# A change to a kernel

A Trainium2 kernel in Tile for eight cores. Each change is traced through the code before it is run; then its result is given, and at the end why.

## The inputs

From the reference program:

~~~python
D_MODEL = 2048
BATCH = 1
SEQ = 256
DEPTH = 2
DEC_BATCH = 1
DEC_SEQ = 512
PAST_LEN = 128
HEAD_DIM = 64
N_HEADS_TOTAL = D_MODEL // HEAD_DIM
H_C = N_HEADS_TOTAL // 4
H_A = (N_HEADS_TOTAL - H_C) // 2
H_B = N_HEADS_TOTAL - H_C - H_A
KV_A = H_A // 4
KV_B = H_B // 4
KV_C = H_C // 4
C_PATTERNS = ((128, 1), (512, 4), (2048, 16))
N_C_GROUPS = len(C_PATTERNS)
D_MIX = (H_A + H_B + H_C) * HEAD_DIM
BLOCK = 128
WIN_A = 128
GRID_W = 64
ROPE_THETA = 10000.0
T5_BUCKETS = 32
T5_MAX_DISTANCE = 1024
N_BIAS_HEADS = H_A + N_C_GROUPS * H_C
RMS_EPS = 1e-6
NEG_INF = -1e30
SPLIT_SIZES = (
    H_A * HEAD_DIM, KV_A * HEAD_DIM, KV_A * HEAD_DIM, H_A * HEAD_DIM,
    H_B * HEAD_DIM, KV_B * HEAD_DIM, KV_B * HEAD_DIM, H_B * HEAD_DIM,
    N_C_GROUPS * H_C * HEAD_DIM, N_C_GROUPS * KV_C * HEAD_DIM, N_C_GROUPS * KV_C * HEAD_DIM, H_C * HEAD_DIM,
)
D_IN_PROJ = sum(SPLIT_SIZES)
kernel_name = "hybrid_parallel_group_encoder"
_drawn_inputs = setup_float32
def setup_float32(seed: int = 0) -> dict:
    key = jax.random.key(0)
    ks = jax.random.split(key, 13)
    f32 = jnp.float32
    return {
        "x_prompt": jax.random.normal(ks[0], (BATCH, SEQ, D_MODEL), f32),
        "x_sample": jax.random.normal(ks[1], (DEC_BATCH, DEC_SEQ, D_MODEL), f32),
        "ln_g": 1.0 + 0.05 * jax.random.normal(ks[2], (DEPTH, D_MODEL), f32),
        "w_in": jax.random.normal(ks[3], (DEPTH, D_MODEL, D_IN_PROJ), f32) * D_MODEL ** -0.5,
        "q_norm_a": 1.0 + 0.05 * jax.random.normal(ks[4], (DEPTH, HEAD_DIM), f32),
        "k_norm_a": 1.0 + 0.05 * jax.random.normal(ks[5], (DEPTH, HEAD_DIM), f32),
        "sink_a": 0.5 * jax.random.normal(ks[6], (DEPTH, H_A), f32),
        "q_norm_b": 1.0 + 0.05 * jax.random.normal(ks[7], (DEPTH, HEAD_DIM), f32),
        "k_norm_b": 1.0 + 0.05 * jax.random.normal(ks[8], (DEPTH, HEAD_DIM), f32),
        "q_norm_c": 1.0 + 0.05 * jax.random.normal(ks[9], (DEPTH, HEAD_DIM), f32),
        "k_norm_c": 1.0 + 0.05 * jax.random.normal(ks[10], (DEPTH, HEAD_DIM), f32),
        "rel_bias": 0.1 * jax.random.normal(ks[11], (T5_BUCKETS, N_BIAS_HEADS), f32),
        "w_out": jax.random.normal(ks[12], (DEPTH, D_MIX, D_MODEL), f32) * D_MIX ** -0.5,
    }
def setup_float32(seed=0):
    import zlib
    import numpy as np
    out = dict(_drawn_inputs(seed))
    spreads = {}
    factors = {'ln_g': 6.004,
     'q_norm_a': 8.0,
     'k_norm_a': 8.0,
     'sink_a': 8.0,
     'q_norm_b': 8.0,
     'k_norm_b': 8.0,
     'q_norm_c': 8.0,
     'k_norm_c': 8.0,
     'rel_bias': 8.0}
    for name, (base, spread) in spreads.items():
        noise = np.random.default_rng([zlib.crc32(name.encode()), seed]).standard_normal(out[name].shape)
        drawn = base * np.exp(spread * noise) if base else spread * noise
        out[name] = jnp.asarray(drawn.astype(out[name].dtype))
    for name, factor in factors.items():
        out[name] = (out[name] * factor).astype(out[name].dtype)
    return out
def setup_inputs():
    return {k: jnp.asarray(v).astype(jnp.bfloat16) for k, v in setup_float32(0).items()}
~~~

## The kernel

This version passes the check below. Parts that the changes do not touch are left out, as marked.

~~~python
import contextlib
import math
import numpy as np
import ml_dtypes
import concourse.bass as bass
from concourse import mybir
dt = mybir.dt
ALU = mybir.AluOpType
ACTF = mybir.ActivationFunctionType
AX = mybir.AxisListType
F32, F32R, F16, BF = dt.float32, dt.float32r, dt.float16, dt.bfloat16
ALL = [list(range(8))]
EPS = 1e-6
NEG = -1e30
TOK = 768
NCH = 16
S_U2 = 1.0 / 64.0
S_MIX = 1.0 / 16.0
WT = 33
NW = 2 * WT + 1
# ... lines 21 to 36 left out
def _consts():
# ... lines 38 to 68 left out
    fl = np.zeros((8, 128, 8), np.float32)
    for pid in range(8):
        a = 1.0 if pid < 4 else 0.0
        j = pid // 2
        fl[pid, :, 0] = a
        fl[pid, :, 1] = 1 - a
        fl[pid, :, 2] = NEG * (1 - a)
# ... lines 76 to 83 stand in the diff
    bo = np.zeros((128, 128), np.float32)
    bo[:64, :64] = 1 / 64
    bo[64:, 64:] = 1 / 64
    c["bones"] = bo
    return c
def kernel(tc, ins, outs):
    nc = tc.nc
    pid = nc.partition_id()
# ... lines 92 to 94 left out
    rem = within(pid - hi * 4, 0, 3)
# ... lines 96 to 99 left out
    cst = {k: nc.inline_tensor(v, name="cst_" + k) for k, v in _consts().items()}
    cst = {k: (v.ap() if hasattr(v, "ap") and callable(v.ap) else v) for k, v in cst.items()}
    SB = tc.tile_pool(name="sb", bufs=1)
    UP = tc.tile_pool(name="up", bufs=1)
    ST = tc.tile_pool(name="st", bufs=1)
    WK = tc.tile_pool(name="wk", bufs=2)
    PB = tc.tile_pool(name="pb", bufs=5, space=bass.MemoryType.PSUM)
    PX = tc.tile_pool(name="px", bufs=3, space=bass.MemoryType.PSUM)
    DR = tc.tile_pool(name="dr", bufs=1, space=bass.MemoryType.DRAM)
    with SB as sb, UP as up, WK as wk, PB as pb, PX as px, DR as dr, contextlib.ExitStack() as es_:
        st = es_.enter_context(ST)
        nc.scalar.preload_act_table_set("natural_log_exp_and_others")
        id32 = sb.tile([128, 128], F32, name="id32", tag="id32")
        nc.sync.dma_start(out=id32[:], in_=cst["ident"][:, :])
        id16 = sb.tile([128, 128], F16, name="id16", tag="id16")
# ... lines 115 to 122 left out
        for c in range(2):
            t = st.tile([128, 6, 1024], BF, name="xn", tag="xn", bufs=2)
            for b in range(2):
                nc.scalar.dma_start(out=t[b * 64:b * 64 + 64, 0:2, :], in_=XR[0][b][:, :, c * 1024:(c + 1) * 1024])
# ... lines 127 to 140 stand in the diff
        nc.sync.dma_start(out=ohg[:], in_=cst["ohg"][:, :])
        jf = sb.tile([128, 128], BF, name="jf", tag="jf")
        nc.sync.dma_start(out=jf[:], in_=cst["flip"][:, :])
# ... lines 144 to 146 left out
        for i, n in enumerate(("k_norm_a", "k_norm_b", "k_norm_c", "q_norm_a", "q_norm_b", "q_norm_c")):
            nc.gpsimd.dma_start(out=nt[2 * i:2 * i + 2, :].rearrange("l (d p) -> l d p", d=2), in_=ins[n][:, :].unsqueeze(1).to_broadcast([2, 2, 64]))
        nc.gpsimd.dma_start(out=nt[12:14, :], in_=ins["ln_g"][1][bass.ds(pid * 256, 256)].rearrange("(t p) -> t p", p=128))
        pg = px.tile([128, 16], BF, name="pg", tag="aux")
# ... lines 151 to 171 stand in the diff
            for k in range(4):
                kt = c * 4 + k
                ps = px.tile([128, TOK], BF, name="pst", tag="aux")
# ... lines 175 to 180 left out
            for b in range(6):
                junk = wk.tile([128, 512], BF, name="junk", tag="rr")
                if b % 3 == 1:
# ... lines 184 to 189 stand in the diff
            koff = 768 + 1920 * jj + 4608 * hi - 1856 * cj
            voff = 960 + 1920 * jj + 4800 * hi - 1856 * cj
            ko = [within(koff + 64 * x + 64 * x * hi, 0, 6592) for x in range(3)]
            vo = [within(voff + 64 * x + 64 * x * hi, 0, 6592) for x in range(3)]
            qo = ab_base + 192 * rem
            qc = [3840 + 512 * g + 64 * pid for g in range(3)]
# ... lines 196 to 213 left out
            wo = sb.tile([128, 8, 2, 256], BF, name=f"wo{l}", tag="wo")
# ... lines 215 to 220 left out
        TABS = []
        def load_tables():
# ... lines 223 to 231 left out
            tp = sb.tile([128, 28, 64], BF, name="tabp", tag="tabp")
            tg = sb.tile([128, 4, 128], BF, name="tg", tag="tg")
            nc.sync.dma_start(out=tg[:], in_=win(7168 + 256, 128, 4, 128))
            tgp = sb.tile([128, 5, 64], BF, name="tgp", tag="tgp")
            for rl in range(2):
                ps_ = slice((1 - rl) * 64, (1 - rl) * 64 + 64)
# ... lines 238 to 243 stand in the diff
        ones32 = sb.tile([128, 128], F32, name="ones32", tag="ones32")
        nc.vector.memset(ones32[:], 1.0)
# ... lines 246 to 248 left out
        nc.vector.tensor_scalar(out=ones_s[:], in0=ones32[:], scalar1=1.0 / (16 * 2048), scalar2=None, op0=ALU.mult)
        pn = px.tile([128, 14], BF, name="pn", tag="aux")
# ... lines 251 to 278 stand in the diff
            t3 = wk.tile([128, 3], F32, name="t3", tag="tiny3")
            for i, n in enumerate(("ka", "kb", "kc")):
                nc.vector.tensor_scalar(out=t3[:, i:i + 1], in0=nv[n], scalar1=flags[:, 3 + i:4 + i], scalar2=None, op0=ALU.mult)
# ... lines 282 to 285 left out
        def rope_tables(l):
            D = F32 if l == 0 else F16
            m = 1 if l == 0 else 2
            out = []
            for nm, N, gains in (("k", 384, kgain[l]), ("q", TOK, qgain[l])):
                for cs, g in (("cos", 0), ("sin", 1)):
                    if nm == "q" and cs == "sin":
                        P = 64
                    else:
                        P = 128
                    b = wk.tile([128, TOK], F32, name="rtb", tag="w768")
                    if nm == "k":
                        nc.scalar.dma_start(out=b[:, :N], in_=cst[cs][bass.ds(kty, 1), :, bass.ds(half * 384, 384)].rearrange("o p t -> (o p) t"))
                    else:
                        nc.scalar.dma_start(out=b[0:64, :], in_=cst[cs][bass.ds(hi, 1), 0:64, :].rearrange("o p t -> (o p) t"))
# ... lines 301 to 307 stand in the diff
            eb = sb.tile([1, TOK], F32R, name="epsb", tag="epsb")
            epb = sb.tile([128, 1], F32, name="epb", tag="epb")
            nc.vector.memset(epb[:], EPS * s * s)
            rb = sb.tile([128, TOK], F32, name="rb", tag="rb")
# ... lines 312 to 319 left out
            dg = wk.tile([128, 6, 128], F32R, name="dg", tag="sqr")
# ... lines 321 to 330 left out
        late = es_.enter_context(tc.tile_pool(name="late", bufs=1, reuse_waits="tile"))
        xres = sb.tile([128, 2, TOK], F32, name="xres", tag="xres")
        def load_res():
# ... lines 334 to 338 left out
            for t in range(2):
                ps = px.tile([128, TOK], BF, name="pst", tag="aux")
# ... lines 341 to 355 stand in the diff
                lw = lambda kt: wt[:, kt, :]
            if dyn:
# ... lines 358 to 396 stand in the diff
            KD = F32 if l == 0 else F16
            QD = F32R if l == 0 else F16
            ckg, skg, cqg, sqg = rts
            kA = sb.tile([128, 384], KD, name=f"kA{l}", tag="kA")
            kB = sb.tile([64, 384], KD, name=f"kB{l}", tag="kB")
# ... lines 402 to 417 stand in the diff
                nc.tensor.transpose(pv[:, b, 0:128], vA[:, b * 128:(b + 1) * 128], id16[:])
                nc.tensor.transpose(pv[:, b, 128:192], vB[64:128, b * 128:(b + 1) * 128], id16[64:128, 64:128])
# ... lines 420 to 422 left out
            with tc.collective(replica_groups=ALL, shared_outs=[kd[:], vall[:]], sems=1) as cc:
                (sm,) = cc.sems
                n = cc.remote_dma_broadcast_einops(kd[:, 0:128, :], kA[:], remote_sem=sm, repeat="R p c -> S R p c")
# ... lines 426 to 444 stand in the diff
                nc.scalar.activation(out=ge[:], in_=gc[:], func=ACTF.Exp, scale=-1.0)
# ... lines 446 to 455 stand in the diff
                t, p0 = kt[i % 3], (i // 3) * 64
                dst = (t[p0:p0 + 64, :].bitcast(F32) if l == 0 else t[p0:p0 + 64, :]).rearrange("p (h t) -> p h t", h=2)
# ... lines 458 to 461 left out
                nc.sync.dma_start(out=dst, in_=kd[bass.ds(sd, 2), bass.ds(x64, 64), :].rearrange("h r t -> r h t"))
                for h_ in range(2):
# ... lines 464 to 581 stand in the diff
        pall = wk.tile([128, TOK], F32, name="pall", tag="w768")
        with tc.collective(replica_groups=ALL, shared_outs=[u2[:], pall[:]], sems=2) as cc:
            ns = []
            for pi, (c0, c1, mx_) in enumerate(((256, TOK, "mixS"), (0, 256, "mixP"))):
                N = c1 - c0
                u2l = late.tile([128, 2, N], F16, name=f"u2l{pi}", tag=mx_)
                sqs = []
                for t in range(2):
                    acc = pb.tile([128, 512], F32, name="acc", tag="sc")
# ... lines 591 to 601 stand in the diff
                nc.vector.tensor_copy(out=part[:, :N], in_=ps[0:16, :N])
                n = cc.remote_dma_broadcast_einops(u2[:, :, :, c0:c1], u2l[:], remote_sem=cc.sems[pi], repeat="R p a t -> S p R a t")
                n += cc.remote_dma_broadcast_einops(pall[:, c0:c1], part[:, :N], remote_sem=cc.sems[pi], repeat="R p c -> S (R p) c")
                ns.append((n, c0, c1))
            for pi, (n, c0, c1) in enumerate(ns):
                cc.wait_inc(cc.sems[pi], n, acquire=[u2[:, :, :, c0:c1], pall[:, c0:c1]])
# ... lines 608 to 616 left out
        wo, mall = layer(1, u2[:].rearrange("p r a t -> p (r a) t"), weights1, stats1, rts1)
# ... lines 618 to 620 left out
        with tc.collective(replica_groups=ALL, shared_outs=[oall[:]], sems=6) as cc:
            ns = []
            for b in (2, 3, 4, 5, 0, 1):
# ... lines 624 to 632 left out
                n = cc.remote_dma_broadcast_einops(oall[:, :, b, :], xf[:, b, :], remote_sem=cc.sems[b], repeat="R p c -> S p R c")
                ns.append((b, n))
            for b, n in ns:
                cc.wait_inc(cc.sems[b], n, acquire=[oall[:, :, b, :]])
# ... lines 637 to 642 left out
~~~

## The check

Each version is built for the chip and then run in the instruction-level simulator with its race detector on. The run must end, and the outputs must be finite and agree with the reference within bounds. A version can fail by a data race, a semaphore race, a deadlock, NaN or inf, wrong values, a read of memory that it has not written, or a refusal by the build. The simulator fills memory that was never written with NaN and refuses most reads of bytes that still belong to an earlier tile. Tile gives a tile its slot at its first write; tiles of one tag take their slots in the order in which the code first writes them, while other ready work may be reordered; a deadlock over slots is found when the kernel is built.

## Change 1, to the kernel above

~~~diff
--- before.py
+++ after.py
@@ -76,8 +76,9 @@
         fl[pid, :, 3] = 1.0 if j == 0 else 0.0
         fl[pid, :, 4] = 1.0 if j == 1 else 0.0
         fl[pid, :, 5] = 1.0 if j >= 2 else 0.0
-        fl[pid, :, 6] = NEG
-        fl[pid, 0:3, 6] = NEG * a
+        fl[pid, :, 6] = -NEG
+        fl[pid, 0:3, 6] = -NEG * a
+        fl[pid, :, 7] = -a
     c["flags"] = fl
     c["ident"] = np.eye(128, dtype=np.float32)
     c["flip"] = np.eye(128, dtype=np.float32)[::-1].astype(ml_dtypes.bfloat16)
@@ -127,14 +128,14 @@
             for d in range(2):
                 nc.sync.dma_start(out=t[:, 2:6, d * 512:(d + 1) * 512], in_=XR[1][:, :, c * 1024 + d * 512:c * 1024 + (d + 1) * 512])
             xn += [t[:, :, 0:512], t[:, :, 512:1024]]
+        flags = sb.tile([128, 8], F32, name="flags", tag="flags")
+        nc.gpsimd.dma_start(out=flags[:], in_=cst["flags"][bass.ds(pid, 1), :, :].rearrange("o p f -> (o p) f"))
         rbs = sb.tile([34, 6], BF, name="rbs", tag="rbs")
         nc.gpsimd.dma_start(out=rbs[32:34, :], in_=cst["neg"][:, :])
         with nc.allow_non_contiguous_dma(reason="small"):
             nc.gpsimd.dma_start(out=rbs[0:32, 0:3], in_=ins["rel_bias"][:, bass.ds(rem * 3, 3)])
             for g in range(3):
                 nc.gpsimd.dma_start(out=rbs[0:32, 3 + g:4 + g], in_=ins["rel_bias"][:, bass.ds(12 + 8 * g + pid, 1)])
-        flags = sb.tile([128, 8], F32, name="flags", tag="flags")
-        nc.sync.dma_start(out=flags[:], in_=cst["flags"][bass.ds(pid, 1), :, :].rearrange("o p f -> (o p) f"))
         oh = sb.tile([34, 7 * NW], BF, name="oh", tag="kA")
         nc.sync.dma_start(out=oh[:], in_=cst["oh"][:, :])
         ohg = sb.tile([34, 385], BF, name="ohg", tag="kB")
@@ -151,21 +152,6 @@
         nc.tensor.transpose(pg[:], glr[:], idb[0:16, 0:16])
         glf = sb.tile([128, NCH], F32, name="glf", tag="glf")
         nc.vector.tensor_copy(out=glf[:], in_=pg[:])
-        rbf = sb.tile([34, 6], BF, name="rbf", tag="rbf")
-        nc.vector.tensor_scalar(out=rbf[:, 0:3], in0=rbs[:, 0:3], scalar1=flags[0:34, 0:1], scalar2=None, op0=ALU.mult)
-        nc.vector.tensor_copy(out=rbf[:, 3:6], in_=rbs[:, 3:6])
-        ln = sb.tile([4, 7, 256], BF, name="ln", tag="tabp")
-        nc.vector.tensor_scalar(out=ln[:], in0=id32[0:4, 0:1].unsqueeze(2).to_broadcast([4, 7, 256]), scalar1=0.0, scalar2=flags[0:4, 6:7], op0=ALU.mult, op1=ALU.add)
-        gln = sb.tile([2, 6, 256], BF, name="gln", tag="rb")
-        nc.vector.memset(gln[:], NEG)
-        pl = px.tile([4, 7 * NW], F32, name="pl", tag="aux")
-        nc.tensor.matmul(pl[:], rbf[:, 0:4], oh[:], start=True, stop=True)
-        nc.vector.tensor_copy(out=ln[:, :, 127 - WT:128 + WT], in_=pl[:].rearrange("p (d t) -> p d t", t=NW))
-        pl2 = px.tile([2, 385], F32, name="pl2", tag="aux")
-        nc.tensor.matmul(pl2[:], rbf[:, 4:6], ohg[:], start=True, stop=True)
-        nc.vector.tensor_copy(out=gln[:, 1, 63:192], in_=pl2[:, 0:129])
-        nc.vector.tensor_copy(out=gln[:, 4, :], in_=pl2[:, 129:385])
-        LD = dr.tile([4 * 1792 + 1536 + 512], BF, name="lines", tag="lines")
         u1 = up.tile([128, NCH, TOK], F32R, name="u1", tag="u1", offset=0)
         ms4 = sb.tile([128, 6, 4], F32, name="ms4", tag="ms4")
         for c in range(4):
@@ -184,6 +170,21 @@
                     nc.vector.tensor_tensor_reduce(out=junk[:], in0=xn[c][:, b, :], in1=xn[c][:, b, :], scale=1.0, scalar=0.0, op0=ALU.mult, op1=ALU.add, accum_out=ms4[:, b, c:c + 1])
                 else:
                     nc.scalar.activation(out=junk[:], in_=xn[c][:, b, :], func=ACTF.Square, accum_out=ms4[:, b, c:c + 1])
+        rbf = sb.tile([34, 6], BF, name="rbf", tag="rbf")
+        nc.vector.tensor_scalar(out=rbf[:, 0:3], in0=rbs[:, 0:3], scalar1=flags[0:34, 7:8], scalar2=None, op0=ALU.mult)
+        nc.vector.tensor_scalar(out=rbf[:, 3:6], in0=rbs[:, 3:6], scalar1=-1.0, scalar2=None, op0=ALU.mult)
+        ln = sb.tile([4, 7, 256], BF, name="ln", tag="tabp")
+        nc.gpsimd.tensor_scalar(out=ln[:], in0=id32[0:4, 0:1].unsqueeze(2).to_broadcast([4, 7, 256]), scalar1=0.0, scalar2=flags[0:4, 6:7], op0=ALU.mult, op1=ALU.add)
+        gln = sb.tile([2, 6, 256], BF, name="gln", tag="rb")
+        nc.gpsimd.memset(gln[:], -NEG)
+        pl = px.tile([4, 7 * NW], F32, name="pl", tag="aux")
+        nc.tensor.matmul(pl[:], rbf[:, 0:4], oh[:], start=True, stop=True)
+        nc.vector.tensor_copy(out=ln[:, :, 127 - WT:128 + WT], in_=pl[:].rearrange("p (d t) -> p d t", t=NW))
+        pl2 = px.tile([2, 385], F32, name="pl2", tag="aux")
+        nc.tensor.matmul(pl2[:], rbf[:, 4:6], ohg[:], start=True, stop=True)
+        nc.vector.tensor_copy(out=gln[:, 1, 63:192], in_=pl2[:, 0:129])
+        nc.vector.tensor_copy(out=gln[:, 4, :], in_=pl2[:, 129:385])
+        LD = dr.tile([4 * 1792 + 1536 + 512], BF, name="lines", tag="lines")
         w_in, w_out = ins["w_in"], ins["w_out"]
         def load_w(l, hook=None):
             W = w_in[l].rearrange("(t p) c -> p t c", p=128)
@@ -238,6 +239,20 @@
                 nc.sync.dma_start(out=tp[ps_, :, :], in_=win((1 - rl) * 256 + 64, 64, 28, 64))
                 nc.sync.dma_start(out=tgp[ps_, :, :], in_=win(7168 + (1 - rl) * 256 + 64, 64, 5, 64))
             TABS.extend([tab, tp, tg, tgp])
+        def unflip():
+            n = 0
+            for t in TABS:
+                v = t[:].rearrange("p a b -> p (a b)")
+                L = v.shape[1]
+                for a in range(0, L, 512):
+                    b = min(L, a + 512)
+                    ps = px.tile([128, 512], F32, name="uf", tag="aux")
+                    nc.tensor.matmul(ps[:, :b - a], jf[:], v[:, a:b], start=True, stop=True)
+                    if n % 2 == 0:
+                        nc.scalar.copy(out=v[:, a:b], in_=ps[:, :b - a])
+                    else:
+                        nc.vector.tensor_copy(out=v[:, a:b], in_=ps[:, :b - a])
+                    n += 1
         weights = load_w(0, load_tables)
         bones = sb.tile([128, 128], F32R, name="bones", tag="bones")
         nc.vector.tensor_copy(out=bones[:], in_=bo32[:])
@@ -251,28 +266,30 @@
         nc.tensor.transpose(pn[:], nt[:], idb[0:14, 0:14])
         nvf = sb.tile([128, 14], F32, name="nvf", tag="nvf")
         nc.vector.tensor_copy(out=nvf[:], in_=pn[:])
-        with nc.allow_non_contiguous_dma(reason="small"):
-            sinks = []
-            for l in range(2):
-                sk = sb.tile([128, 3], BF, name=f"skb{l}", tag=f"skb{l}")
-                nc.gpsimd.dma_start(out=sk[:], in_=ins["sink_a"][l:l + 1, bass.ds(rem * 3, 3)].to_broadcast([128, 3]))
-                s2 = sb.tile([128, 3], F32, name=f"sk{l}", tag=f"sk{l}")
-                nc.vector.tensor_scalar(out=s2[:], in0=sk[:], scalar1=flags[:, 0:1], scalar2=flags[:, 2:3], op0=ALU.mult, op1=ALU.add)
-                s3 = sb.tile([128, 3], F32, name=f"nsk{l}", tag=f"nsk{l}")
-                nc.vector.tensor_scalar(out=s3[:], in0=s2[:], scalar1=-1.0, scalar2=None, op0=ALU.mult)
-                sinks.append((s2, s3))
-        gl2f = sb.tile([128, 2], F32, name="gl2f", tag="gl2f")
-        nc.vector.tensor_scalar(out=gl2f[:], in0=nvf[:, 12:14], scalar1=S_U2, scalar2=None, op0=ALU.mult)
+        def load_sinks():
+            with nc.allow_non_contiguous_dma(reason="small"):
+                for l in range(2):
+                    sk = sb.tile([128, 3], BF, name=f"skb{l}", tag=f"skb{l}")
+                    nc.gpsimd.dma_start(out=sk[:], in_=ins["sink_a"][l:l + 1, bass.ds(rem * 3, 3)].to_broadcast([128, 3]))
+                    s2 = sb.tile([128, 3], F32, name=f"sk{l}", tag=f"sk{l}")
+                    nc.vector.tensor_scalar(out=s2[:], in0=sk[:], scalar1=flags[:, 0:1], scalar2=flags[:, 2:3], op0=ALU.mult, op1=ALU.add)
+                    s3 = sb.tile([128, 3], F32, name=f"nsk{l}", tag=f"nsk{l}")
+                    nc.vector.tensor_scalar(out=s3[:], in0=s2[:], scalar1=-1.0, scalar2=None, op0=ALU.mult)
+                    sinks.append((s2, s3))
+            gl2f = sb.tile([128, 2], F32, name="gl2f", tag="gl2f")
+            nc.vector.tensor_scalar(out=gl2f[:], in0=nvf[:, 12:14], scalar1=S_U2, scalar2=None, op0=ALU.mult)
+            return gl2f
+        sinks = []
         SWAP = [(i + 16) % 32 for i in range(32)]
         qgain, kgain = [], []
         for l in range(2):
             nv = {n: nvf[:, 2 * i + l:2 * i + l + 1] for i, n in enumerate(("ka", "kb", "kc", "qa", "qb", "qc"))}
             ga = sb.tile([128, 2], F32, name=f"qg{l}", tag=f"qg{l}")
             t1 = wk.tile([128, 2], F32, name="t1", tag="tiny")
-            nc.vector.tensor_scalar(out=t1[0:64, 0:1], in0=nv["qa"][0:64], scalar1=flags[0:64, 0:1], scalar2=0.125, op0=ALU.mult, op1=ALU.mult)
-            nc.vector.tensor_scalar(out=t1[0:64, 1:2], in0=nv["qb"][0:64], scalar1=flags[0:64, 1:2], scalar2=0.125, op0=ALU.mult, op1=ALU.mult)
+            nc.vector.tensor_scalar(out=t1[0:64, 0:1], in0=nv["qa"][0:64], scalar1=flags[0:64, 0:1], scalar2=-0.125, op0=ALU.mult, op1=ALU.mult)
+            nc.vector.tensor_scalar(out=t1[0:64, 1:2], in0=nv["qb"][0:64], scalar1=flags[0:64, 1:2], scalar2=-0.125, op0=ALU.mult, op1=ALU.mult)
             nc.vector.tensor_tensor(out=ga[0:64, 0:1], in0=t1[0:64, 0:1], in1=t1[0:64, 1:2], op=ALU.add)
-            nc.vector.tensor_scalar(out=ga[64:128, 0:1], in0=nv["qc"][64:128], scalar1=0.125, scalar2=None, op0=ALU.mult)
+            nc.vector.tensor_scalar(out=ga[64:128, 0:1], in0=nv["qc"][64:128], scalar1=-0.125, scalar2=None, op0=ALU.mult)
             nc.vector.stream_shuffle(out=ga[:, 1:2], in_=ga[:, 0:1], mask=SWAP)
             qgain.append(ga)
             ka = sb.tile([128, 2], F32, name=f"kg{l}", tag=f"kg{l}")
@@ -301,7 +318,7 @@
                         if cs == "cos":
                             nc.scalar.dma_start(out=b[64:128, :], in_=cst[cs][0, 64:128, :])
                     t = sb.tile([128, m * N], D, name=f"rt{nm}{cs}{l}", tag=f"rt{nm}{cs}")
-                    nc.gpsimd.tensor_scalar(out=t[:P, 0:N], in0=b[:P, :N], scalar1=gains[:P, g:g + 1], scalar2=None, op0=ALU.mult)
+                    nc.scalar.activation(out=t[:P, 0:N], in_=b[:P, :N], func=ACTF.Copy, scale=gains[:P, g:g + 1])
                     out.append(t)
             return out
         def stats(pss, s):
@@ -341,15 +358,12 @@
                 for b in range(6):
                     nc.tensor.transpose(ps[:, b * 128:(b + 1) * 128], xo[:, b, t * 128:(t + 1) * 128], idb[:])
                 nc.vector.tensor_copy(out=xres[:, t, :], in_=ps[:])
-        cast_rr = [0]
         def proj(l, wt, u, dyn):
             if l == 0:
                 wr = []
                 for q in range(4):
                     t = wk.tile([128, 4, 128], F32R, name="wr", tag="wr", bufs=5)
-                    eng = (nc.gpsimd, nc.vector)[cast_rr[0] % 2]
-                    cast_rr[0] += 1
-                    eng.tensor_copy(out=t[:], in_=wt[:, q * 4:q * 4 + 4, :])
+                    nc.gpsimd.tensor_copy(out=t[:], in_=wt[:, q * 4:q * 4 + 4, :])
                     wr.append(t)
                 lw = lambda kt: wr[kt // 4][:, kt % 4, :]
             else:
@@ -358,39 +372,55 @@
                 acc = pb.tile([128, 512], F32, name="acc", tag="sc")
                 for kt in range(NCH):
                     nc.tensor.matmul(acc[:, 0:384], lw(kt), u[:, kt, bass.ds(half * 384, 384)], start=kt == 0, stop=kt == NCH - 1)
-                return [(acc[:, 0:384], 0, 384)]
-            out = []
+                yield (acc[:, 0:384], 0, 384)
+                return
             for a, b in ((256, TOK), (0, 256)):
                 acc = pb.tile([128, 512], F32, name="acc", tag="sc")
-                out.append((acc[:, :b - a], a, b))
-            for kt in range(NCH):
-                for acc, a, b in out:
-                    nc.tensor.matmul(acc, lw(kt), u[:, kt, a:b], start=kt == 0, stop=kt == NCH - 1)
-            return out
-        def normed(l, acc, N, ebrow, cosg, sing, dst, P):
+                for kt in range(NCH):
+                    nc.tensor.matmul(acc[:, :b - a], lw(kt), u[:, kt, a:b], start=kt == 0, stop=kt == NCH - 1)
+                    if kt in ((5, 10) if a else (7,)):
+                        yield None
+                yield (acc[:, :b - a], a, b)
+        def drain(g):
+            for _ in g:
+                pass
+        def normed_g(l, pieces, N, ebrow, cosg, sing, dst, P, extra=None):
             RD = F32 if l == 0 else F16
             sq = wk.tile([128, TOK], F32R, name="sq", tag="sqr")
             raw = wk.tile([128, TOK], RD, name="raw", tag="w768")
-            for ps, a, b in acc:
-                nc.scalar.activation(out=sq[:, a:b], in_=ps, func=ACTF.Square)
-                nc.scalar.copy(out=raw[:, a:b], in_=ps)
             r = wk.tile([128, TOK], F32, name="r", tag="rr")
-            for _, a, b in acc:
+            def ssq(a, b):
                 ps = px.tile([128, 512], F32, name="pss", tag="aux")
                 nc.tensor.matmul(ps[:, :b - a], bones[:], sq[:, a:b], start=True, stop=False)
                 nc.tensor.matmul(ps[:, :b - a], onesr[0:1, :], ebrow(a, b), start=False, stop=True)
                 nc.scalar.activation(out=r[:, a:b], in_=ps[:, :b - a], func=ACTF.Ln)
+            pend = None
+            for piece in pieces:
+                if pend is not None:
+                    ssq(*pend)
+                    pend = None
+                if piece is not None:
+                    ps, a, b = piece
+                    nc.scalar.activation(out=sq[:, a:b], in_=ps, func=ACTF.Square)
+                    nc.scalar.copy(out=raw[:, a:b], in_=ps)
+                    pend = (a, b)
+                yield
+            if extra is not None:
+                extra(raw)
+            ssq(*pend)
             r2 = r if l == 0 else wk.tile([128, TOK], F16, name="r2", tag="rr")
-            nc.scalar.activation(out=r2[:, :N], in_=r[:, :N], func=ACTF.Exp, scale=-0.5)
             t1 = wk.tile([128, TOK], RD, name="t1q", tag="w768")
             (nc.gpsimd if l == 0 else nc.vector).tensor_tensor(out=t1[:, :N], in0=raw[:, :N], in1=cosg[:, :N], op=ALU.mult)
             sh = wk.tile([128, TOK], RD, name="sh", tag="sqr")
             nc.vector.stream_shuffle(out=sh[:P, :N], in_=raw[:P, :N], mask=SWAP)
             nc.vector.tensor_tensor(out=sh[:P, :N], in0=sh[:P, :N], in1=sing[:P, :N], op=ALU.mult)
             nc.vector.tensor_tensor(out=t1[:P, :N], in0=t1[:P, :N], in1=sh[:P, :N], op=ALU.add)
+            nc.scalar.activation(out=r2[:, :N], in_=r[:, :N], func=ACTF.Exp, scale=-0.5)
             D = dst.shape[0]
             nc.vector.tensor_tensor(out=dst, in0=t1[:D, :N], in1=r2[:D, :N], op=ALU.mult)
-            return raw
+            yield
+        gl2f_ = []
+        TPC = []
         def layer(l, u, weights, get_stats, rts):
             wts, wo = weights
             hsl = bass.ds(half * 384, 384)
@@ -402,16 +432,15 @@
             vA = sb.tile([128, 384], F16, name=f"vA{l}", tag="vA")
             vB = sb.tile([128, 384], F16, name=f"vB{l}", tag="vB")
             ebk = lambda a, b: eb[0:1, hsl]
-            acc = proj(l, wts[0], u, True)
+            acc0 = next(proj(l, wts[0], u, True))
             eb, rb = get_stats()
             rbk = wk.tile([128, 384], F32, name="rbk", tag="rbk", bufs=1)
             nc.gpsimd.tensor_copy(out=rbk[:], in_=rb[:, hsl])
-            normed(l, acc, 384, ebk, ckg, skg, kA[:], 128)
-            acc = proj(l, wts[1], u, True)
-            raw = normed(l, acc, 384, ebk, ckg, skg, kB[:], 64)
-            nc.vector.tensor_tensor(out=vB[64:128, :], in0=raw[64:128, 0:384], in1=rbk[64:128, :], op=ALU.mult)
-            acc = proj(l, wts[2], u, True)
-            nc.vector.tensor_tensor(out=vA[:], in0=acc[0][0], in1=rbk[:], op=ALU.mult)
+            drain(normed_g(l, iter([acc0]), 384, ebk, ckg, skg, kA[:], 128))
+            drain(normed_g(l, proj(l, wts[1], u, True), 384, ebk, ckg, skg, kB[:], 64,
+                           extra=lambda raw: nc.vector.tensor_tensor(out=vB[64:128, :], in0=raw[64:128, 0:384], in1=rbk[64:128, :], op=ALU.mult)))
+            acc = next(proj(l, wts[2], u, True))
+            nc.vector.tensor_tensor(out=vA[:], in0=acc[0], in1=rbk[:], op=ALU.mult)
             vs = sb.tile([128, 3, 192], F16, name=f"vs{l}", tag="vs")
             pv = px.tile([128, 3, 192], F16, name="pv", tag="aux")
             for b in range(3):
@@ -426,19 +455,18 @@
                 n += cc.remote_dma_broadcast_einops(kd[:, 128:192, :], kB[:], remote_sem=sm, repeat="R p c -> S R p c")
                 n += cc.remote_dma_broadcast_einops(vall[:], vs[:].rearrange("p a b -> p (a b)"), remote_sem=sm, repeat="R p c -> S p R c")
                 cc.wait_inc(sm, n, acquire=[kd[:], vall[:]])
-            qt, sg = [], []
             ebq = lambda a, b: eb[0:1, a:b]
+            qt = [late.tile([128, TOK], QD, name=f"qt{i}_{l}", tag=f"qt{i}") for i in range(3)]
+            sg = [late.tile([128, TOK], F16, name=f"sg{i}_{l}", tag=f"sg{i}") for i in range(2)]
             def do_q(i):
-                t = late.tile([128, TOK], QD, name=f"qt{i}_{l}", tag=f"qt{i}")
-                acc = proj(l, wts[3 + i], u, False)
-                normed(l, acc, TOK, ebq, cqg, sqg, t[:], 64)
-                qt.append(t)
+                return normed_g(l, proj(l, wts[3 + i], u, False), TOK, ebq, cqg, sqg, qt[i][:], 64)
             def do_g(i):
-                acc = proj(l, wts[6 + i], u, False)
-                t = late.tile([128, TOK], F16, name=f"sg{i}_{l}", tag=f"sg{i}")
                 gr = wk.tile([128, TOK], F16, name="gr", tag="w768")
-                for ps, a, b in acc:
-                    nc.vector.tensor_tensor(out=gr[:, a:b], in0=ps, in1=rb[:, a:b], op=ALU.mult)
+                for piece in proj(l, wts[6 + i], u, False):
+                    if piece is not None:
+                        ps, a, b = piece
+                        nc.vector.tensor_tensor(out=gr[:, a:b], in0=ps, in1=rb[:, a:b], op=ALU.mult)
+                    yield
                 gc = wk.tile([128, TOK], F16, name="gc", tag="w768")
                 nc.vector.tensor_scalar(out=gc[:], in0=gr[:], scalar1=-40.0, scalar2=None, op0=ALU.max)
                 ge = wk.tile([128, TOK], F32, name="ge", tag="rr")
@@ -446,10 +474,10 @@
                 nc.scalar.activation(out=ge[:], in_=ge[:], func=ACTF.Ln, bias=1.0)
                 gs = wk.tile([128, TOK], F16, name="gs", tag="rr")
                 nc.scalar.activation(out=gs[:], in_=ge[:], func=ACTF.Exp, scale=-1.0)
-                nc.vector.tensor_tensor(out=t[:], in0=gr[:], in1=gs[:], op=ALU.mult)
-                sg.append(t)
-            do_q(0)
-            do_g(0)
+                nc.vector.tensor_tensor(out=sg[i][:], in0=gr[:], in1=gs[:], op=ALU.mult)
+                yield
+            drain(do_q(0))
+            drain(do_g(0))
             kt = [late.tile([128, TOK], QD, name=f"kt{i}_{l}", tag=f"kt{i}") for i in range(3)]
             V = late.tile([128, 6, 6, 64], F16, name=f"V{l}", tag="V")
             for i in (0, 3, 1, 4, 2, 5):
@@ -464,118 +492,162 @@
                     vsrc = vall[:, bass.ds(sd + h_, 1), :].rearrange("p o (b c) -> p (o b) c", c=192)
                     nc.gpsimd.tensor_copy(out=V[:, h_ * 3:h_ * 3 + 3, i, :], in_=vsrc[:, :, bass.ds(x64, 64)])
             if l == 0:
+                gl2f_.append(load_sinks())
+                unflip()
                 load_res()
+            drain(do_q(1))
             ev = [0]
             tab, tabp, tg, tgp = TABS
-            def unit(nq, pw, strips, nkb, vmap, ph, mt, qc0, snk, mix):
-                Q = nq * 128
-                p = wk.tile([128, 1024], F16, name="p", tag="p", bufs=3)
-                ng = sum(len(st_[1]) for st_ in strips)
-                one = ng == nq
-                mx = wk.tile([128, 2], F32, name="mx", tag="mx", bufs=6)
-                nm = mx if (one and snk is None) else wk.tile([128, 2], F32, name="nm", tag="nm", bufs=6)
-                den = wk.tile([128, 2], F32, name="den", tag="den", bufs=6)
-                exps = []
-                gi = 0
-                for mms, groups in strips:
-                    s = pb.tile([128, 512], F32, name="s", tag="sc")
-                    for c0, n, qb, i, ks, bias in mms:
-                        p0 = (i // 3) * 64
-                        o = s[:, c0:c0 + n]
-                        nc.tensor.matmul(o, qt[i % 3][p0:p0 + 64, qb * 128:qb * 128 + 128], kt[i % 3][p0:p0 + 64, ks:ks + n], start=True, stop=False)
-                        nc.tensor.matmul(o, jf[:], bias, start=False, stop=True)
-                    gn = len(groups)
-                    w = groups[0][2]
-                    c0 = groups[0][1]
-                    if gn == 2:
-                        nc.vector.reduce_max(out=mx[:, gi:gi + 2], in_=s[:, 0:2 * w].rearrange("p (g w) -> p g w", w=w), axis=AX.X, negate=True)
-                    else:
-                        nc.vector.reduce_max(out=mx[:, gi:gi + 1], in_=s[:, c0:c0 + w], axis=AX.X, negate=True)
-                    if one and snk is not None:
-                        nc.vector.tensor_scalar(out=nm[:, gi:gi + gn], in0=mx[:, gi:gi + gn], scalar1=snk[1], scalar2=None, op0=ALU.min)
-                    for jq, c0, w, pc in groups:
-                        exps.append((s, jq, c0, w, pc, gi))
-                        gi += 1
-                if not one:
-                    nc.vector.tensor_tensor(out=nm[:, 0:1], in0=mx[:, 0:1], in1=mx[:, 1:2], op=ALU.min)
-                es = None
-                if snk is not None:
-                    es = wk.tile([128, 2], F32, name="es", tag="es", bufs=6)
-                for s, jq, c0, w, pc, g in exps:
-                    if snk is not None and g == 0 and len(strips) == 1:
-                        nc.scalar.activation(out=es[:, 0:nq], in_=nm[:, 0:nq], func=ACTF.Exp, bias=snk[0])
-                    nc.scalar.activation(out=p[:, pc:pc + w], in_=s[:, c0:c0 + w], func=ACTF.Exp, bias=nm[:, jq:jq + 1], accum_out=den[:, g:g + 1])
-                    if snk is not None and g == 0 and len(strips) == 2:
-                        nc.scalar.activation(out=es[:, 0:nq], in_=nm[:, 0:nq], func=ACTF.Exp, bias=snk[0])
-                if snk is not None:
-                    nc.vector.tensor_tensor(out=den[:, :nq], in0=den[:, :nq], in1=es[:, :nq], op=ALU.add)
-                elif not one:
-                    nc.vector.tensor_tensor(out=den[:, 0:1], in0=den[:, 0:1], in1=den[:, 1:2], op=ALU.add)
-                ri = wk.tile([128, 2], F32, name="ri", tag="ri", bufs=6)
-                nc.vector.reciprocal(out=ri[:, :nq], in_=den[:, :nq])
-                dg = wk.tile([128, 2, 128], F16, name="dgh", tag="dgh", bufs=3)
-                for jq in range(nq):
-                    nc.vector.tensor_scalar(out=dg[:, jq, :], in0=id16[:], scalar1=ri[:, jq:jq + 1], scalar2=None, op0=ALU.mult)
-                pt = wk.tile([128, 6, 256], F16, name="pt", tag="pt", bufs=2)
-                per = 512 // Q
-                for k0 in range(0, nkb, per):
-                    kn = min(per, nkb - k0)
-                    pp = px.tile([128, 512], F32, name="pp", tag="aux")
-                    for k in range(kn):
-                        for jq in range(nq):
-                            nc.tensor.matmul(pp[:, k * Q + jq * 128:k * Q + jq * 128 + 128], p[:, jq * pw + (k0 + k) * 128:jq * pw + (k0 + k) * 128 + 128], dg[:, jq, :], start=True, stop=True)
-                    dst = pt[:, k0:k0 + kn, 0:Q]
-                    src = pp[:, 0:kn * Q].rearrange("p (k q) -> p k q", q=Q)
-                    ev[0] += 1
-                    if ev[0] % 4 == 0:
-                        nc.vector.tensor_copy(out=dst, in_=src)
-                    else:
-                        nc.scalar.copy(out=dst, in_=src)
-                y = px.tile([128, 256], F32, name="y", tag="aux")
-                nmm = len(vmap)
-                for m, (k, blk, slot, q0, q1) in enumerate(vmap):
-                    nc.tensor.matmul(y[ph:ph + 64, q0:q1], V[:, blk, slot, :], pt[:, k, q0:q1], start=m == 0, stop=m == nmm - 1)
-                mc = qc0 - 256 if qc0 >= 256 else qc0
-                nc.vector.scalar_tensor_tensor(out=mix[ph:ph + 64, mt, mc:mc + Q], in0=y[ph:ph + 64, 0:Q], scalar=S_MIX, in1=sg[mt][ph:ph + 64, qc0:qc0 + Q], op0=ALU.mult, op1=ALU.mult)
+            class Unit:
+                def __init__(self, nq, pw, strips, nkb, vmap, ph, mt, qc0, snk, mix, post=None):
+                    self.a = (nq, pw, strips, nkb, vmap, ph, mt, qc0, snk, mix)
+                    self.post = post
+                def A(self):
+                    nq, pw, strips, nkb, vmap, ph, mt, qc0, snk, mix = self.a
+                    self.p = wk.tile([128, 1024], F16, name="p", tag="p", bufs=4)
+                    self.den = wk.tile([128, 2], F32, name="den", tag="den", bufs=8)
+                    self.nm = wk.tile([128, 2], F32, name="nm", tag="nm", bufs=8)
+                    self.same = sum(len(x[2]) for x in strips) != nq
+                    if self.same:
+                        m0 = wk.tile([128, 2], F32, name="m0", tag="m0", bufs=8)
+                    exps = []
+                    gi = 0
+                    for si, (mms, bias, groups) in enumerate(strips):
+                        s = pb.tile([128, 512], F32, name="s", tag="sc")
+                        for c0, n, qb, i, ks in mms:
+                            p0 = (i // 3) * 64
+                            nc.tensor.matmul(s[:, c0:c0 + n], qt[i % 3][p0:p0 + 64, qb * 128:qb * 128 + 128], kt[i % 3][p0:p0 + 64, ks:ks + n], start=True, stop=True)
+                        for (jq, c0, w, pc), bs in zip(groups, bias):
+                            sv = s[:, c0:c0 + w]
+                            if len(bs.shape) == 3:
+                                sv = sv.rearrange("p (a b) -> p a b", a=bs.shape[1])
+                            if self.same:
+                                acc = m0[:, 0:1] if si == 0 else self.nm[:, 0:1]
+                                init = -NEG if si == 0 else m0[:, 0:1]
+                            else:
+                                acc = self.nm[:, gi:gi + 1]
+                                init = -NEG if snk is None else snk[1]
+                            nc.vector.tensor_tensor_reduce(out=sv, in0=bs, in1=sv, scale=1.0, scalar=init, op0=ALU.add, op1=ALU.min, accum_out=acc)
+                            exps.append((s, jq, c0, w, pc, gi))
+                            gi += 1
+                    for s, jq, c0, w, pc, g in exps:
+                        nc.scalar.activation(out=self.p[:, pc:pc + w], in_=s[:, c0:c0 + w], func=ACTF.Exp, bias=self.nm[:, jq:jq + 1], scale=-1.0, accum_out=self.den[:, g:g + 1])
+                    if snk is not None:
+                        self.es = wk.tile([128, 2], F32, name="es", tag="es", bufs=8)
+                        nc.scalar.activation(out=self.es[:, 0:nq], in_=self.nm[:, 0:nq], func=ACTF.Exp, bias=snk[0])
+                def C(self):
+                    nq, pw, strips, nkb, vmap, ph, mt, qc0, snk, mix = self.a
+                    den = self.den
+                    if snk is not None:
+                        nc.vector.tensor_tensor(out=den[:, :nq], in0=den[:, :nq], in1=self.es[:, :nq], op=ALU.add)
+                    elif self.same:
+                        nc.vector.tensor_tensor(out=den[:, 0:1], in0=den[:, 0:1], in1=den[:, 1:2], op=ALU.add)
+                    ri = wk.tile([128, 2], F32, name="ri", tag="ri", bufs=8)
+                    nc.vector.reciprocal(out=ri[:, :nq], in_=den[:, :nq])
+                    self.dg = wk.tile([128, 2, 128], F16, name="dgh", tag="dgh", bufs=3)
+                    for jq in range(nq):
+                        nc.vector.tensor_scalar(out=self.dg[:, jq, :], in0=id16[:], scalar1=ri[:, jq:jq + 1], scalar2=None, op0=ALU.mult)
+                def D(self):
+                    nq, pw, strips, nkb, vmap, ph, mt, qc0, snk, mix = self.a
+                    Q = nq * 128
+                    p, dg = self.p, self.dg
+                    self.pt = wk.tile([128, 6, 256], F16, name="pt", tag="pt", bufs=2)
+                    per = 512 // Q
+                    for k0 in range(0, nkb, per):
+                        kn = min(per, nkb - k0)
+                        pp = px.tile([128, 512], F32, name="pp", tag="aux")
+                        for k in range(kn):
+                            for jq in range(nq):
+                                nc.tensor.matmul(pp[:, k * Q + jq * 128:k * Q + jq * 128 + 128], p[:, jq * pw + (k0 + k) * 128:jq * pw + (k0 + k) * 128 + 128], dg[:, jq, :], start=True, stop=True)
+                        dst = self.pt[:, k0:k0 + kn, 0:Q]
+                        src = pp[:, 0:kn * Q].rearrange("p (k q) -> p k q", q=Q)
+                        ev[0] += 1
+                        if ev[0] % 2 == 0:
+                            nc.vector.tensor_copy(out=dst, in_=src)
+                        else:
+                            nc.scalar.copy(out=dst, in_=src)
+                def E(self):
+                    nq, pw, strips, nkb, vmap, ph, mt, qc0, snk, mix = self.a
+                    Q = nq * 128
+                    y = px.tile([128, 256], F32, name="y", tag="aux")
+                    nmm = len(vmap)
+                    for m, (k, blk, slot, q0, q1) in enumerate(vmap):
+                        nc.tensor.matmul(y[ph:ph + 64, q0:q1], V[:, blk, slot, :], self.pt[:, k, q0:q1], start=m == 0, stop=m == nmm - 1)
+                    mc = qc0 - 256 if qc0 >= 256 else qc0
+                    nc.vector.scalar_tensor_tensor(out=mix[ph:ph + 64, mt, mc:mc + Q], in0=y[ph:ph + 64, 0:Q], scalar=S_MIX, in1=sg[mt][ph:ph + 64, qc0:qc0 + Q], op0=ALU.mult, op1=ALU.mult)
+                    if self.post is not None:
+                        self.post()
+            def run_units(units, t0, t1, filler):
+                n = len(units)
+                with tc.manual_schedule(engines={mybir.EngineType.PE}):
+                    for t in range(t0, t1):
+                        if 0 <= t - 3 < n:
+                            units[t - 3].E()
+                        if 0 <= t - 2 < n:
+                            units[t - 2].D()
+                        if 0 <= t - 1 < n:
+                            units[t - 1].C()
+                        if t < n:
+                            units[t].A()
+                        if filler is not None:
+                            next(filler, None)
+                            next(filler, None)
             fl = lambda ap: ap.rearrange("p a b -> p (a b)")
             TB = lambda i, r: fl(tab[:, 7 * i + 3 - r:7 * i + 7 - r, :])
             TP = lambda i, b: fl(tabp[:, 7 * i + 2 - 2 * b:7 * i + 6 - 2 * b, :])
             SK = lambda i: (sinks[l][0][:, i:i + 1], sinks[l][1][:, i:i + 1])
             def ab_s(i):
-                for pr in range(2):
-                    unit(2, 512, [([(0, 512, 2 + r, i, 256, TB(i, r))], [(r - 2 * pr, 0, 512, (r - 2 * pr) * 512)]) for r in (2 * pr, 2 * pr + 1)], 4,
-                         [(k, 2 + k, i, 0, 256) for k in range(4)], (i % 2) * 64, i // 2, 256 + pr * 256, SK(i), mixS)
+                return [
+                    Unit(2, 512, [([(0, 512, 2 + r, i, 256)], [TB(i, r)], [(r - 2 * pr, 0, 512, (r - 2 * pr) * 512)]) for r in (2 * pr, 2 * pr + 1)], 4,
+                         [(k, 2 + k, i, 0, 256) for k in range(4)], (i % 2) * 64, i // 2, 256 + pr * 256, SK(i), mixS) for pr in range(2)]
             def ab_p(i):
-                unit(2, 256, [([(b * 256, 256, b, i, 0, TP(i, b)) for b in range(2)], [(b, b * 256, 256, b * 256) for b in range(2)])], 2,
+                return Unit(2, 256, [([(b * 256, 256, b, i, 0) for b in range(2)], [TP(i, b) for b in range(2)], [(b, b * 256, 256, b * 256) for b in range(2)])], 2,
                      [(k, k, i, 0, 256) for k in range(2)], (i % 2) * 64, i // 2, 0, SK(i), mixP)
-            def c_s(r):
-                unit(1, 768, [([(0, 512, 2 + r, 3, 256, TB(3, r))], [(0, 0, 512, 0)]),
-                              ([(g * 128, 128, 2 + r, 4 + g, 256 + r * 128, tg[:, 3 * g, :]) for g in range(2)], [(0, 0, 256, 512)])], 6,
-                     [(k, 2 + k, 3, 0, 128) for k in range(4)] + [(4 + g, 2 + r, 4 + g, 0, 128) for g in range(2)], 64, 1, 256 + r * 128, None, mixS)
-            def c_p():
-                unit(2, 512, [([(0, 256, b, 3, 0, TP(3, b))] + [(256 + g * 128, 128, b, 4 + g, b * 128, fl(tgp[:, 3 * g:3 * g + 2, :])) for g in range(2)], [(b, 0, 512, b * 512)]) for b in range(2)], 4,
-                     [(0, 0, 3, 0, 256), (1, 1, 3, 0, 256)] + [(2 + g, b, 4 + g, b * 128, b * 128 + 128) for g in range(2) for b in range(2)], 64, 1, 0, None, mixP)
+            def c_s(r, post=None):
+                return Unit(1, 768, [([(0, 512, 2 + r, 3, 256)], [TB(3, r)], [(0, 0, 512, 0)]),
+                                     ([(g * 128, 128, 2 + r, 4 + g, 256 + r * 128) for g in range(2)], [tg[:, 0:4:3, :]], [(0, 0, 256, 512)])], 6,
+                     [(k, 2 + k, 3, 0, 128) for k in range(4)] + [(4 + g, 2 + r, 4 + g, 0, 128) for g in range(2)], 64, 1, 256 + r * 128, None, mixS, post)
+            def c_p(post=None):
+                return Unit(2, 512, [([(0, 256, b, 3, 0)] + [(256 + g * 128, 128, b, 4 + g, b * 128) for g in range(2)], [TPC[b][:]], [(b, 0, 512, b * 512)]) for b in range(2)], 4,
+                            [(0, 0, 3, 0, 256), (1, 1, 3, 0, 256)] + [(2 + g, b, 4 + g, b * 128, b * 128 + 128) for g in range(2) for b in range(2)], 64, 1, 0, None, mixP, post)
             mixS = late.tile([128, 2, 512], F16, name=f"mixS{l}", tag="mixS")
             mixP = late.tile([128, 2, 256], F16, name=f"mixP{l}", tag="mixP")
-            do_q(1)
-            ab_s(0)
-            do_q(2)
-            ab_s(1)
-            do_g(1)
-            ab_s(2)
+            if l == 0:
+                for b in range(2):
+                    t = sb.tile([128, 512], BF, name=f"tpc{b}", tag=f"tpc{b}")
+                    nc.gpsimd.tensor_copy(out=t[:, 0:256], in_=TP(3, b))
+                    for g in range(2):
+                        nc.gpsimd.tensor_copy(out=t[:, 256 + g * 128:384 + g * 128], in_=fl(tgp[:, 3 * g:3 * g + 2, :]))
+                    TPC.append(t)
             mall = up.tile([128, 8, 2, TOK], F16, name=f"mall{l}", tag=f"mall{l}", offset=0)
-            with tc.collective(replica_groups=ALL, shared_outs=[mall[:]], sems=2) as cc:
-                for r in range(4):
-                    c_s(r)
-                n0 = cc.remote_dma_broadcast_einops(mall[:, :, :, 256:TOK], mixS[:], remote_sem=cc.sems[0], repeat="R p a t -> S p R a t")
-                for i in range(3):
-                    ab_p(i)
-                c_p()
-                n1 = cc.remote_dma_broadcast_einops(mall[:, :, :, 0:256], mixP[:], remote_sem=cc.sems[1], repeat="R p a t -> S p R a t")
-                cc.wait_inc(cc.sems[0], n0, acquire=[mall[:, :, :, 256:TOK]])
-                cc.wait_inc(cc.sems[1], n1, acquire=[mall[:, :, :, 0:256]])
+            box = []
+            cnt = []
+            def send(k):
+                def f():
+                    cc = box[0]
+                    out, src = ((mall[:, :, 0, 256:TOK], mixS[:, 0, :]), (mall[:, :, 1, 256:TOK], mixS[:, 1, :]), (mall[:, :, :, 0:256], mixP[:]))[k]
+                    pat = "R p t -> S p R t" if k < 2 else "R p a t -> S p R a t"
+                    cnt.append(cc.remote_dma_broadcast_einops(out, src, remote_sem=cc.sems[k], repeat=pat))
+                return f
+            units = ab_s(0) + ab_s(1) + ab_s(2) + [c_s(r, send(1) if r == 3 else None) for r in range(4)] + [ab_p(i) for i in range(3)] + [c_p(send(2))]
+            units[3].post = None
+            def fill():
+                yield from do_q(2)
+                yield from do_g(1)
+            f = fill()
+            run_units(units, 0, 5, f)
+            with tc.manual_schedule(engines={mybir.EngineType.PE}):
+                drain(f)
+            with tc.collective(replica_groups=ALL, shared_outs=[mall[:]], sems=3) as cc:
+                box.append(cc)
+                units[5].post = send(0)
+                run_units(units, 5, len(units) + 3, None)
+                cc.wait_inc(cc.sems[0], cnt[0], acquire=[mall[:, :, 0, 256:TOK]])
+                cc.wait_inc(cc.sems[1], cnt[1], acquire=[mall[:, :, 1, 256:TOK]])
+                cc.wait_inc(cc.sems[2], cnt[2], acquire=[mall[:, :, :, 0:256]])
             return wo, mall
-        wo, mall = layer(0, u1, weights, stats0, rope_tables(0))
+        rts0 = rope_tables(0)
+        wo, mall = layer(0, u1, weights, stats0, rts0)
         rts1 = rope_tables(1)
         weights1 = load_w(1)
         u2 = up.tile([128, 8, 2, TOK], F16, name="u2", tag="u2", offset=24576)
@@ -591,11 +663,11 @@
                     for k in range(16):
                         nc.tensor.matmul(acc[:, :N], wo[:, k // 2, k % 2, t * 128:(t + 1) * 128], mall[:, k // 2, k % 2, c0:c1], start=k == 0, stop=k == 15)
                     nc.vector.scalar_tensor_tensor(out=xres[:, t, c0:c1], in0=acc[:, :N], scalar=1.0 / S_MIX, in1=xres[:, t, c0:c1], op0=ALU.mult, op1=ALU.add)
-                    nc.scalar.activation(out=u2l[:, t, :], in_=xres[:, t, c0:c1], func=ACTF.Copy, scale=gl2f[:, t:t + 1])
+                    nc.scalar.activation(out=u2l[:, t, :], in_=xres[:, t, c0:c1], func=ACTF.Copy, scale=gl2f_[0][:, t:t + 1])
                     sq = wk.tile([128, TOK], F32R, name="sq", tag="sqr")
                     nc.gpsimd.tensor_tensor(out=sq[:, :N], in0=xres[:, t, c0:c1], in1=xres[:, t, c0:c1], op=ALU.mult)
                     sqs.append(sq)
-                part = wk.tile([16, 512], F32, name="part", tag="part", bufs=1)
+                part = wk.tile([16, 512], F32, name="part", tag="rr")
                 ps = px.tile([128, 512], F32, name="pss", tag="aux")
                 for t in range(2):
                     nc.tensor.matmul(ps[:, :N], onesr[:], sqs[t][:, :N], start=t == 0, stop=t == 1)
~~~

### Trace

1. The diff in order.
- `flags` column 6 changes sign, and column 7 becomes `-a`.
- The `flags` DMA moves to the gpsimd queue, ahead of `rbs`.
- The block `rbf`/`ln`/`gln`/`pl`/`pl2`/`LD` moves behind the c loop. It is negated, and two fills go to gpsimd.
- `unflip` is added. It uses tag `aux` and rewrites `TABS` in place.
- Sinks and `gl2f` move into `load_sinks`. Query gains are negated.
- Rope multiplies go to ScalarE. `proj` and `normed` become generators.
- `unit` becomes `Unit` with A, C, D, E. `p` has 4 bufs, the small tags 8, and `m0` and `tpc0/1` are new.
- The mix collective has 3 semaphores and three sends.
- `part` moves to tag `rr`.

2. Flags and lines. Does the sign hold everywhere? `rbf[:, 0:3]` is `rbs * -a` and columns 3:6 are `rbs * -1`. The fill is `-NEG` = +1e30, with rows 0 to 2 giving 0 when a = 0. `gln` is filled with `-NEG`. Every line therefore equals minus its earlier value. Column 7 is written for all 128 partitions before the `rbs` product reads it. The sink still uses columns 0 and 2, which are unchanged.

3. Moved block. `ln` shares `tabp` and `gln` shares `rb`; `oh` and `ohg` sit in `kA` and `kB`. First writes remain `ln`, then `tp` in `load_tables`; `gln`, then `rb` in the stats; `oh`, then `kA0`. The gpsimd fills touch only SBUF. The vector copies that overlay them touch the same tile, so Tile orders them. `LD` is created before `load_w`, whose hook reads it.

4. `unflip`. The old code added `jf.T @ bias` inside every score group. The new code computes `jf.T @ v` once for each 512-column chunk and writes it back as bf16. `tp` has 28*64 = 1792 columns: chunks 0–512, 512–1024, 1024–1536 and 1536–1792. `tgp` has 320, one chunk. Each output is one bf16 value times 1 plus zeros; 1e30 times 0 is 0, so nothing becomes inf. `uf` is 2 KiB, one bank. Is it run once? It sits under `if l == 0`, so layer 1 sees unflipped tables, as its `Unit` expects.

5. Query sign. `ga` takes -0.125 in all three products, and the shuffled column copies `ga`, so both the cos and the sin gains are negative and q becomes -q. Key gains stay positive. The score in `s` is minus the old one, and adding the negated bias gives minus the full logit. `nm` is a min, equal to minus the max. `Exp` with `scale=-1.0` and bias `nm` is exp(logit - max). For sinks the reduction starts from `snk[1]` = -sink, and `es` is exp(nm + sink). Both match the old formula.

6. Reduce operands. `tensor_tensor_reduce(out=sv, in0=bs, in1=sv, ... accum_out=acc)` has one PSUM tensor input and an fp32 PSUM output. The Trainium skill's PSUM page allows one PSUM tensor input and 4-byte writes, and pointer scalars do not count. `tg[:, 0:4:3, :]` picks rows 0 and 3 as [128,2,128], and `sv` is reshaped with a=2. `TB` is 4*128 = 512 and `TP` 4*64 = 256, matching w. Whether the builder takes an AP as `scalar` is not printed for this op.

7. Unit shapes. First, `ab_s(0)` pr=0: two strips, one group each, nq=2, `same` false; `nm` and `den` columns 0 and 1 are written. A middle unit, `c_s(0)`: two groups, nq=1, `same` true. `m0[:,0:1]` comes first, then `nm[:,0:1]` seeded by `m0`; both exps use jq=0, and `den` 0 and 1 are summed. `nm` column 1 is never read. Last, `c_p`: two strips of w=512 with `TPC[b]`, filled 0–256, 256–384 and 384–512. Three `start=True` matmuls land in one bank, but on disjoint columns with nothing accumulating later. The skill's PSUM page says only bits are cleared, so the data survive.

8. Generators. `do_q` yields after kt 5, kt 10, piece, kt 7, piece and the final block: 6 steps. `do_g` also takes 6. `run_units(units, 0, 5, f)` takes 10 steps. Is `qt[2]` written before unit 4 reads it? Step 6 falls at t=2; unit 4's A is at t=4. Closed. `sg[1]` is first needed by unit 4's E at t=7, after `drain(f)`. `qt[1]` is written by `drain(do_q(1))` before any unit. `acc0 = next(proj(...))` emits all 16 matmuls before its yield.

9. Slots. `p` is written at t and read by D at t+2, so at most 3 live tiles against 4. `dgh` lives from t+1 to t+2, 2 of 3. `pt` lives from t+2 to t+3, and E precedes the next D, so 2 suffice. `sc`: two `s` tiles plus one open `acc`, 3 of 5. `aux`: `y`, two `pp` and `pss`, each emptied by the copy behind it. In `w768` the fill goes `raw`, `t1`, `gr`, `gc` in sequence, since `do_g(1)` starts only after `do_q(2)` ends; units use none of `w768`, `sqr` or `rr`. With these slot counts, PE held in code order only waits for earlier code.

10. `wr`: four tiles stay live over both passes of `proj`, then the next `proj` takes the fifth and waits for old ones; all earlier reads are already ahead in PE order.

11. Can a peer overwrite `u1` through `mall`? `mall0` is 8*2*768*2 = 24576 bytes at offset 0, inside `u1`'s 49152. The remaining `u1` reads are in the fill, drained before `tc.collective(... shared_outs=[mall[:]])` opens. The units read only `qt`, `kt`, `V` and tables. The `up.tile` call is earlier, but the slot is taken at the first write. Tile makes the first write of `mall` wait for the last use of `u1`, whose bytes it takes, so this is likely closed.

12. Sends. There are 6+4+3+1 = 14 units; E runs to t=16, matching `len(units) + 3` = 17. `send(0)` fires in unit 5's E at t=8; mixS row 0 comes from units 0 to 3, E at t=3 to 6. `send(1)` is at unit 9, after units 4 to 9 fill both halves of row 1. `send(2)` is at unit 13, after all mixP writes. `cnt` is appended in order 0, 1, 2, and each wait uses its own semaphore and count. All three callbacks run with `box[0]` set, since t starts at 5. The output views of `send(0)` and `send(1)` are [128,8,512], fitting `R p t -> S p R t`.

13. Moved reads. `sinks` is filled by `load_sinks` before `SK` is evaluated, and `gl2f_[0]` is read after layer 0. `part` is 2048 bytes within `rr`'s 3072. Growth: one `p` buffer of 2048 and `tpc` 2048, less `part` 2048, plus small tags; no total can be formed.

14. Weighing. No fault was followed to a failure. The riskiest new accesses are the remote writes over `u1`, likely closed by the wait for the last use of `u1`. The residual doubt is the builder's acceptance of the AP seed and of a manual schedule inside a collective. The forecast is a pass.

Verdict before the run: it passes the check (chance of passing: 77 in 100).

### Result

The version passed the check.

## Why change 1 passed

A near version read memory that it had not written, or went out of bounds:

~~~text
concourse.bass_interp.WorkerFailure: Worker process crashed during simulation: 1 (exit code 1), 2 (exit code 1), 4 (exit code 1), 5 (exit code 1), 7 (exit code 1), 8 (exit code 1)
Worker 1 raised RuntimeError: Attempt to read data for sbuf tensor qt2_0_622 (id: 120) accessed memory that's potentially conflicting with
- xn_135 (line 125, id: 11)
(The other workers' errors are in this exception's `raised`, and on stderr.)
~~~

From that version to this one:

~~~diff
--- before.py
+++ after.py
@@ -592,4 +592,5 @@
                         if filler is not None:
                             next(filler, None)
+                            next(filler, None)
             fl = lambda ap: ap.rearrange("p a b -> p (a b)")
             TB = lambda i, r: fl(tab[:, 7 * i + 3 - r:7 * i + 7 - r, :])
~~~

The tightest place is the read of `qt[2]` by unit 4, the first unit of `ab_s(2)`. Its only writer is the last step of `do_q(2)`, `nc.vector.tensor_tensor(out=dst, ...)` in `normed_g`, and that now runs in pieces between units.

`do_q(2)` takes six steps: None at kt 5 and 10, a piece, None at kt 7, a piece, then the final block. In `run_units` the filler follows `units[t].A()`. With two `next(filler, None)` per trip, steps 5 and 6 fall in t=2, so eight steps precede unit 4's A at t=4, and the write stands ahead of the read in code order.

The near version has one `next`. Only four steps precede that A; step 5 follows it and step 6 comes in `drain(f)`. The score matmul therefore reads a tile whose first write is still to come, and no earlier write exists for Tile to order it after. The message matches: the read of `qt2_0_622` met bytes still belonging to `xn_135`, which likely occupied that space before the `late` pool. The only differing line is the second `next`.

The rule is in the check's statement: a tile gets its slot at its first write, and most reads of an earlier tile's bytes are refused. The generator order comes from the code.

On a chip. No chip run of this version is shown, and a pass in the simulator leaves that open.

The trace in hindsight. The forecast was right. Step 8 decided it, by placing the sixth step at t=2 ahead of unit 4's A at t=4. No conclusion is false, but two remarks are inexact. Step 11 says that the units read only `qt`, `kt`, `V` and tables, while they also read `sg`, the sinks and `id16`; none of these is `u1`. Step 14 calls the remote writes over `u1` new, while the earlier version already sent into `mall` at offset 0; only their split into three sends and their timing are new. Step 14 ranks the remote writes over `u1` as riskiest, while the near version broke at the access closed in step 8. Step 11 rests partly on unprinted behaviour: `drain(f)` places this core's `u1` reads before the collective, but how a peer learns of that is not in the printed lines. The result settles, for the build and simulator, step 6's doubt about an AP as `scalar`, step 13's unformed space total and step 14's doubt about `manual_schedule` inside a collective.

To carry over. When straight-line work becomes a generator advanced between other stages, count its yields up to the last write of each result and check that this step is issued before the first stage that reads it, including whether the filler runs before or after that stage within a trip.
